# A change to a kernel

A Trainium2 kernel in Tile. Each change is traced through the code before it is run; then its result is given, and at the end why.

## The inputs

From the reference program:

~~~python
D_MODEL = 1024
BATCH = 1
SEQ = 256
DEPTH = 1
ATT_HEADS = 8
ATT_KV_HEADS = 2
ATT_HEAD_DIM = 64
ATT_GROUP = ATT_HEADS // ATT_KV_HEADS
WINDOW = 128
BLOCK = 128
ML_HEADS = 4
ML_HEAD_DIM = 128
ML_CHUNK = 64
CONV_WIDTH = 4
MEM_LEN = 256
X_HEADS = 4
X_HEAD_DIM = 128
N_GROUPS = 4
EXPERTS_PER_GROUP = 8
N_EXPERTS = N_GROUPS * EXPERTS_PER_GROUP
TOP_K = 2
D_EXPERT = 512
MOE_BLOCK = 128
EPS = 1e-6
ATT_Q = ATT_HEADS * ATT_HEAD_DIM
ATT_KV = ATT_KV_HEADS * ATT_HEAD_DIM
ML_W = ML_HEADS * ML_HEAD_DIM
MIX_WIDTH = ATT_Q + ML_W
IN_SPLITS = [ATT_Q, ATT_KV, ATT_KV, 2 * ML_W, ML_W, ML_W, 2 * ML_HEADS]
IN_COLS = sum(IN_SPLITS)
IN_OFFSETS = [int(v) for v in np.cumsum(IN_SPLITS)[:-1]]
DEPTH_2 = 2
N_MIXERS = 4
D_FF = 2816
REL_BUCKETS = 32
REL_MAX_DIST = 2048
REL_HEADS = 8
A_HEADS = 8
A_HEAD_DIM = D_MODEL // A_HEADS
IDX_HEADS = 8
IDX_DIM = 64
TOPK_MAX = 256
Q_BLOCK = 128
A_IN = 3 * D_MODEL + IDX_HEADS * IDX_DIM + IDX_DIM + IDX_HEADS
B_CHUNK = 128
B_GROUPS = 8
def setup_inputs(seed=0):
    out = dict(first_inputs(seed))
    for name, value in second_inputs(seed + 1).items():
        if name != "x":
            out[name + "_2"] = value
    return out
def setup_inputs(seed=0):
    import zlib
    import numpy as np
    out = dict(_drawn_inputs(seed))
    spreads = {}
    factors = {'norm_cross': 8.0,
     'norm_mem': 4.162,
     'b_router_group': 16.131,
     'b_router_expert': 4.452,
     'b_b_in_2': 4.06,
     'b_ln_g_2': 3.416,
     'b_ln_b_2': 8.0,
     'norm_ffn': 3.106,
     'b_b_sp_2': 3.334}
    for name, (base, spread) in spreads.items():
        noise = np.random.default_rng([zlib.crc32(name.encode()), seed]).standard_normal(out[name].shape)
        drawn = base * np.exp(spread * noise) if base else spread * noise
        out[name] = __import__('jax').numpy.asarray(drawn.astype(out[name].dtype))
    for name, factor in factors.items():
        out[name] = (out[name] * factor).astype(out[name].dtype)
    return out
~~~

## The kernel

This version passes the check below. Parts that the changes do not touch are left out, as marked.

~~~python
import math
from contextlib import ExitStack
import numpy as np
import concourse.bass as bass
import concourse.tile as tile
from concourse import mybir
F32 = mybir.dt.float32
F32R = mybir.dt.float32r
I32 = mybir.dt.int32
AF = mybir.ActivationFunctionType
ALU = mybir.AluOpType
AX = mybir.AxisListType
PSUM = bass.MemoryType.PSUM
DRAM = bass.MemoryType.DRAM
P = 128
S = 256
NT = 2
D = 1024
KD = 8
DFF = 2816
EPS = 1e-6
NEG = -1.0e30
R_RAW = 2
R_W = 3
WIDE = True
WIDE2 = True
FINE = 6
# ... lines 28 to 37 stand in the diff
            ("norm_ffn", 8), ("conv_b", 8), ("conv_w", 32), ("norm_g_2", 48), ("norm_final", 8))
VEC = {}
_r = 0
for _n, _k in VEC_ROWS:
    VEC[_n] = _r
    _r += _k
NVEC = _r
# ... lines 45 to 51 stand in the diff
    vec = np.concatenate([given[n].reshape(-1, P) for n, _ in VEC_ROWS], 0)
    def rows(w):
        return w.reshape(KD, P, -1).transpose(1, 0, 2).reshape(P, -1)
    def wide(v):
        return np.broadcast_to(v.reshape(1, -1), (P, v.size))
    rw = np.concatenate([given["w_router_group"][0], given["w_router_expert"][0]], 1)
# ... lines 58 to 73 stand in the diff
    j = np.arange(P)[None, :]
    j2 = np.arange(2 * P)[None, :]
    f = np.float32
    ident = (p == j).astype(f)
    tri_inc = (p <= j).astype(f)
    tri_str = (p < j).astype(f)
    tril = (p >= j).astype(f)
# ... lines 81 to 94 stand in the diff
    me = REL_BUCKETS // 2
    df = np.maximum(d, 1).astype(f)
    large = me + (np.log(df / f(me)) / f(math.log(REL_MAX_DIST / me)) * f(REL_BUCKETS - me)).astype(np.int32)
    large = np.minimum(large, REL_BUCKETS - 1)
# ... lines 99 to 105 stand in the diff
        for stage in stages:
            self.starts.update(range(len(self.pieces), len(self.pieces) + FINE))
            self.stage, self.open = stage, False
            if stage == "moe":
                self.moe()
            elif stage in ("f00", "f01", "f10", "f11"):
                i, j = int(stage[1]), int(stage[2])
                for c in range(0, DFF, 256):
                    self.a(w["ffn_w_in_2"][i, j], (c, 256), (DFF + c, 256))
                self.o(w["ffn_w_out_2"][i, j], DFF // P)
            elif hasattr(self, stage):
                getattr(self, stage)()
    def add(self, kk, n, *parts, pair=False, place=None):
        i = len(self.pieces)
        self.pieces.append((kk, n, parts, pair))
        if self.open and place is None and i >= FINE:
            key, at, members = self.loads[-1]
            members.append(i)
            self.open = False
        else:
            key = self.stage
            self.loads.append((key, self.size.get(key, 0) if place is None else place, [i]))
# ... lines 128 to 133 left out
    def a(self, w, *cols, place=None):
        for kp in range(2):
# ... lines 136 to 144 left out
    def o(self, w, K):
        self.starts.update(range(len(self.pieces), len(self.pieces) + FINE_O))
        for half in range(2):
            for k0 in range(0, K, 4):
                kk = min(4, K - k0)
# ... lines 150 to 165 left out
    def moe(self):
        def down(e):
            for kp in range(2):
                self.add(2, 1024, (self.w["w_e_down"][0, e][kp * 256:kp * 256 + 256], 0, 1024),
                         place=None if kp else (e * 3 + 2) * P * 4096)
# ... lines 171 to 195 left out
    def packed(self):
        out = {"w_" + k: np.empty(n, np.float32) for k, n in self.size.items()}
        for key, place, members in self.loads:
            width, at = sum(self.cols(i) for i in members), 0
            rows = out["w_" + key][place:place + P * width].reshape(P, width)
            for i in members:
                kk, n, parts, _ = self.pieces[i]
# ... lines 203 to 207 left out
class Net:
    def __init__(self, ctx, tc, io, plan):
        self.tc, self.nc, self.io = tc, tc.nc, io
        nc = self.nc
        self.uid = 0
        self.rel = None
        self.nrm, self.nxt, self.after = None, None, None
# ... lines 215 to 217 left out
        self.free, self.raws, self.more = [self.rawp] * R_RAW, {}, None
        self.sm = ctx.enter_context(tc.tile_pool(name="sm", bufs=2, side="right"))
        self.xtp = ctx.enter_context(tc.tile_pool(name="xt", bufs=1))
        self.whp = ctx.enter_context(tc.tile_pool(name="wh", bufs=R_W))
        self.wlp = ctx.enter_context(tc.tile_pool(name="wl", bufs=R_W))
        self.ps = ctx.enter_context(tc.tile_pool(name="ps", bufs=2, space=PSUM))
# ... lines 224 to 234 left out
        for pk, pt in ((PACK0, p0), (PACK1, p1), (PACK2, p2)):
# ... lines 236 to 239 left out
        self.ident, self.vecT, self.causal, self.distm = v["ident"], v["vecT"], v["causal"], v["distm"]
# ... lines 241 to 244 left out
    def g(self, name, off, k):
        c = VEC[name] + off + k
        return self.vecT[:, c:c + 1]
    def n(self, s):
        self.uid += 1
        return f"{s}{self.uid}"
    def acc(self):
        return self.ps.tile([P, 512], F32, name=self.n("acc"), tag="acc", bufs=4)
    def ptr(self):
        return self.ps.tile([P, 512], F32, name=self.n("ptr"), tag="tr", bufs=2)
    def pmi(self):
        return self.ps.tile([P, 512], F32, name=self.n("pmi"), tag="mi", bufs=2)
    def t(self, pool, shape, tag, bufs=1, dt=F32):
        return pool.tile(list(shape), dt, name=self.n(tag), tag=tag, bufs=bufs)
    def bcast(self, dst, row):
        self.nc.gpsimd.dma_start(dst, bass.AP(tensor=row.tensor, offset=row.offset,
                                              ap=[[0, P]] + [list(a) for a in row.ap]))
# ... lines 262 to 273 left out
        kk, n, _, pair = self.plan.pieces[i]
# ... lines 275 to 277 left out
        hi = self.whp.tile([P, 2048], F32R, name=self.n("wh"), tag="wh")
        lo = self.wlp.tile([P, 2048], F32R, name=self.n("wl"), tag="wl")
# ... lines 280 to 295 left out
    def piece(self, kk, n, look=True):
        i = self.at
        self.at += 1
        assert self.plan.pieces[i][:2] == (kk, n), (i, self.plan.pieces[i][:2], kk, n)
        if look or i >= self.prepared:
            self.ahead(i)
        return self.done.pop(i)
# ... lines 303 to 307 left out
    def fetch_more(self):
        while self.fetched < len(self.plan.loads):
            if self.more is not None and self.plan.loads[self.fetched][0] not in ("cross", "moe"):
                self.free = [pool for pool in self.free if pool is not self.more]
            if not self.free:
                break
            self.fetch(self.fetched)
            self.fetched += 1
    def mm3(self, ps, ah, al, bh, bl, start, stop):
        mm = self.nc.tensor.matmul
        mm(ps, ah, bh, start=start, stop=False)
        mm(ps, ah, bl, start=False, stop=False)
        mm(ps, al, bh, start=False, stop=stop)
    def split(self, hi, lo, src):
        self.nc.scalar.copy(hi, src)
        self.nc.vector.tensor_tensor(lo, src, hi.bitcast(F32), ALU.subtract)
# ... lines 324 to 349 left out
    def rstd(self, ss, n, ncol=2):
        nc = self.nc
        v = self.sm.tile([P, NT], F32, name=self.n("rv"), tag="rv", bufs=2)
        if ncol == 2:
            nc.vector.tensor_tensor(v, ss[:, :, 0], ss[:, :, 1], ALU.add)
            src = v
        else:
            src = ss[:, :, 0]
        nc.vector.tensor_scalar(v, src, 1.0 / n, EPS, op0=ALU.mult, op1=ALU.add)
        return self.rsqrt(v)
    def transp(self, src, k0, hi, lo, d0, nk, g=None, wide=False):
        nc = self.nc
        for k in range(nk):
# ... lines 363 to 367 left out
            else:
                gc = self.g(g[0], g[1], k) if isinstance(g, tuple) else g[:, k:k + 1]
# ... lines 370 to 372 left out
    def xt(self, pool=None, bufs=1):
        pool = pool or self.xtp
        return (pool.tile([P, KD, S], F32R, name=self.n("xh"), tag="xh", bufs=bufs),
                pool.tile([P, KD, S], F32R, name=self.n("xl"), tag="xl", bufs=bufs))
# ... lines 377 to 380 left out
    def norm_half(self, half):
# ... lines 382 to 386 left out
        if name == "norm_ffn":
            xT = hi.bitcast(F32)
            for k in range(k0, k0 + 4):
# ... lines 390 to 398 left out
                rw = self.v["rw"].rearrange("p (k n) -> p k n", k=KD)
# ... lines 400 to 408 left out
        if half == 1:
            self.nrm = (hi, lo, self.rstd(ss, D))
    def norm_T(self, name, off):
        if self.nrm is None:
# ... lines 413 to 418 left out
    def rows_of(self, pool, rstd):
        nc = self.nc
        dg = self.t(pool, [P, NT, P], "rdg")
        for t in range(NT):
            nc.vector.tensor_scalar(dg[:, t], self.ident, rstd[:, t:t + 1], None, op0=ALU.mult)
        pr = self.pmi()[:, :S]
        nc.tensor.matmul(pr, self.ones, dg.rearrange("p t s -> p (t s)"), start=True, stop=True)
        rB = self.t(pool, [P, S], "rB")
        nc.scalar.copy(rB, pr)
        return rB
    def norm2_start(self, pool, off):
        nc = self.nc
        gg = self.t(self.sm, [P, KD], "gg", 1)
        a, b = VEC["norm_final"], VEC["norm_g_2"] + off
        nc.vector.tensor_tensor(gg, self.vecT[:, a:a + KD], self.vecT[:, b:b + KD], ALU.mult)
        gb = self.t(pool, [P, D], "gb")
        self.bcast(gb, self.io["norm_final"])
        self.n2 = gg, gb, self.t(self.sm, [P, NT, 2], "ss", 2), self.t(self.sm, [P, NT, 2], "ss2", 1)
    def norm2_half(self, half):
        nc = self.nc
        gg, gb, s1, s2 = self.n2
        if half == 0:
            self.nrm = self.xt()
        hi, lo = self.nrm[:2]
        cs = slice(half * 512, half * 512 + 512)
        self.transp(self.x, half * 4, hi, lo, half * 4, 4, gg[:, half * 4:half * 4 + 4], WIDE2)
        self.stats(self.x[:, :, cs], s1, half)
        for t in range(NT):
            nc.vector.tensor_tensor(self.x[:, t, cs], self.x[:, t, cs], gb[:, cs], ALU.mult)
        self.stats(self.x[:, :, cs], s2, half)
        if half == 0:
            return
        r1 = self.rstd(s1, D)
# ... lines 452 to 455 left out
        nc.vector.tensor_scalar(v, v, 1.0 / D, EPS, op0=ALU.mult, op1=ALU.add)
# ... lines 457 to 461 left out
    def norm2_T(self):
        (hi, lo, r), self.nrm, self.nxt = self.nrm, None, self.after
        for t in range(NT):
            for half in range(2):
                cs = slice(half * 512, half * 512 + 512)
                self.nc.vector.tensor_scalar(self.x[:, t, cs], self.x[:, t, cs], self.r1[:, t:t + 1], None,
                                             op0=ALU.mult)
        return hi, lo, r
    def projA(self, xt, n, evac, mid=None):
        acc = [self.acc() for _ in range(NT)]
        for kp in range(2):
            wh, wl = self.piece(4, n)
            for k in range(4):
                kk = kp * 4 + k
                for t in range(NT):
                    tt = slice(t * P, t * P + P)
# ... lines 478 to 483 left out
    def projB(self, xt, evac, n=256):
        wh, wl = self.piece(KD, n)
        for j in range(n // P):
            cs = slice(j * P, j * P + P)
# ... lines 488 to 491 left out
    def outproj(self, hi, lo, K, scale, mid=None, end=None):
        nc = self.nc
        for half in range(2):
            cs = slice(half * 512, half * 512 + 512)
            acc = [self.acc() for _ in range(NT)]
            def step(k, t, wh, wl):
                tt = slice(t * P, t * P + P)
# ... lines 499 to 505 left out
            for k0 in range(0, stop, 4):
                kk = min(4, K - k0)
                wh, wl = self.piece(kk, 512)
# ... lines 509 to 515 left out
            if stop < K:
                w = [self.piece(min(4, K - k0), 512) for k0 in range(stop, K, 4)]
                for t in range(NT):
                    for k in range(stop, K):
                        wh, wl = w[(k - stop) // 4]
# ... lines 521 to 530 left out
    def final_norm(self, pool, row, out):
        nc = self.nc
        gb = self.t(pool, [P, D], "gb")
# ... lines 534 to 536 left out
        def end(half, t):
            cs = slice(half * 512, half * 512 + 512)
# ... lines 539 to 552 left out
    def ffn(self, off, i, j, first=False, dp=None, last=None):
        nc, io = self.nc, self.io
        hi, lo, rstd = self.norm2_T() if first else self.norm_T("norm_g_2", off)
        KF = DFF // P
        with self.tc.tile_pool(name=self.n("ffn"), bufs=1) as pool:
# ... lines 558 to 581 left out
        nc, io = self.nc, self.io
        with self.tc.tile_pool(name="mix", bufs=1) as pool:
# ... lines 584 to 724 left out
        nc.scalar.activation(e, e, AF.Exp, scale=-1.0)
# ... lines 726 to 768 left out
        nc.scalar.activation(em, em, AF.Exp, scale=-1.0)
# ... lines 770 to 822 left out
    def cross(self):
        nc, io = self.nc, self.io
        hi, lo, rstd = self.norm_T("norm_cross", 0)
        with self.tc.tile_pool(name="cross", bufs=1) as pool:
# ... lines 827 to 833 left out
            mv = self.t(pool, [P, NT, 512], "mv")
# ... lines 835 to 837 left out
            for t in range(NT):
# ... lines 839 to 841 left out
                for h0 in range(0, 4, 2):
                    ps = self.pmi()
# ... lines 844 to 849 left out
                    for i in range(2):
                        h = h0 + i
                        nc.scalar.activation(p[:, h], pv[:, i], AF.Exp, bias=mx[:, h:h + 1], scale=sc[:, t:t + 1],
# ... lines 853 to 857 left out
                for c in range(2):
                    pt = self.ptr()
                    for h in range(4):
                        nc.tensor.transpose(pt[:, h * P:(h + 1) * P], p[:, h, c * P:(c + 1) * P], self.ident)
                    v = pt.rearrange("p (h s) -> p h s", h=4)
                    (nc.scalar.copy if c == 0 else nc.vector.tensor_copy)(pT[:, c, :, t * P:(t + 1) * P], v)
            self.projA(self.memT, 512, lambda t, ps: nc.scalar.copy(mv[:, t], ps))
            for h in range(4):
                po = self.pmi()[:, :S]
                for c in range(2):
                    nc.tensor.matmul(po, mv[:, c, h * P:(h + 1) * P], pT[:, c, h], start=c == 0, stop=c == 1)
                self.split(oh[:, h], ol[:, h], po)
            self.outproj(oh, ol, 4, 1.0)
# ... lines 871 to 889 stand in the diff
            nc.vector.tensor_copy(lT, self.lp)
# ... lines 891 to 901 stand in the diff
                return self.t(pool, [P, NT, n], tag) if n > 1 else self.t(pool, [P, NT], tag)
            def wide(v, n):
                return v[:, :, None].to_broadcast([P, NT, n])
            lg = rt("rlg", 36)
            for t in range(NT):
                nc.vector.scalar_tensor_tensor(lg[:, t], lp[:, t], rstd[:, t:t + 1], rb, op0=ALU.mult, op1=ALU.add)
            gl, el = lg[:, :, 0:4], lg[:, :, 4:36]
            def first(v, mx, idx, n, tag):
# ... lines 910 to 919 left out
            gi = least(first(gl, [gm[:, t:t + 1] for t in range(NT)], g4, 4, "rg"), "rgi")
            off = rt("roff", 4)
            for t in range(NT):
                nc.vector.tensor_scalar(off[:, t], g4, gi[:, t:t + 1], 1.0, op0=ALU.is_equal, op1=ALU.subtract)
            me = rt("rme", NE)
            nc.vector.scalar_tensor_tensor(me.rearrange("p t (g e) -> p t g e", g=4),
                                           off[:, :, :, None].to_broadcast([P, NT, 4, 8]), -NEG,
# ... lines 927 to 930 left out
            q1 = first(me, [m8[:, t, 0:1] for t in range(NT)], g32, NE, "r1")
# ... lines 932 to 937 left out
            G, A1, A2 = rt("rG", NE), rt("rA1", NE), rt("rA2", NE)
# ... lines 939 to 949 left out
            pos = self.t(pool, [P, 2, NT], "rpos")
# ... lines 951 to 954 left out
            for t in range(NT):
                for i, a in enumerate((A1, A2)):
                    jk = self.t(pool, [P, NE], "rjk", 4)
                    nc.vector.scalar_tensor_tensor(jk, a[:, t], 1.0, rk[:, t], op0=ALU.mult, op1=ALU.mult,
                                                   accum_out=pos[:, i, t:t + 1])
            Go = self.t(pool, [P, NT, NE], "rGo")
            flag = self.t(pool, [P, 1], "rflag", 1, I32)
            tm = rt("rtm", NE)
            def weights():
                ge = rt("rge", 4)
                nc.vector.tensor_tensor(ge, gl, wide(gm, 4), ALU.subtract)
# ... lines 966 to 968 left out
                nc.vector.tensor_tensor(ex, m8[:, :, 1], m8[:, :, 0], ALU.subtract)
# ... lines 970 to 973 left out
                nc.vector.tensor_tensor(G, A1, wide(p1, NE), ALU.mult)
                nc.vector.tensor_tensor(tm, A2, wide(p2, NE), ALU.mult)
                nc.vector.tensor_tensor(G, G, tm, ALU.add)
            def count_over():
                nc.vector.scalar_tensor_tensor(Go, ov, 2.0 ** -20, G, op0=ALU.mult, op1=ALU.mult)
                cnt = self.t(pool, [P, 1], "rcnt")
                nc.vector.scalar_tensor_tensor(tm, A.bitcast(F32), 2.0 ** -20, ov, op0=ALU.mult, op1=ALU.mult, accum_out=cnt)
                fp = self.pmi()[:, :1]
                nc.tensor.matmul(fp, self.ones, cnt, start=True, stop=True)
# ... lines 983 to 1077 stand in the diff
            for i, _ in enumerate(prep(0)):
                if i == 0:
# ... lines 1080 to 1117 stand in the diff
                nc.vector.tensor_tensor(xs, xsh[:, t].bitcast(F32), xsl[:, t].bitcast(F32), ALU.add)
# ... lines 1119 to 1130 stand in the diff
                        r = rows(e, wi, slice(k0, k0 + 2))
                        for k in range(k0, k0 + 2):
                            for t in range(NT):
# ... lines 1134 to 1180 stand in the diff
        nc.gpsimd.dma_start(oneh, io["c_rel"])
        tab = self.t(pool, [REL_BUCKETS, 8], "atab")
        nc.gpsimd.dma_start(tab, io["rel_table_2"])
        scr = dp.tile([8, 384], F32, name="ascr")
        self.rel = dp.tile([P, 8 * 384], F32, name="ascr2")
        def run():
            ps = self.pmi()[:8, :384]
# ... lines 1188 to 1191 left out
            self.bcast(self.rel, scr.rearrange("h i -> (h i)"))
        return run
    def mixer_a(self):
        nc, io = self.nc, self.io
        with self.tc.tile_pool(name="ma", bufs=1) as pool, self.tc.tile_pool(name="mad", bufs=1, space=DRAM) as dp:
            oh, ol = self.xt(pool)
            lgs = [self.t(pool, [P, 8, P], "alg0"), self.t(pool, [P, 8, S], "alg1")]
            if self.rel is None:
                self.rel_rows(pool, dp)()
            a = self.rel[:, :]
# ... lines 1202 to 1204 left out
            hi, lo, rstd = self.norm_T("norm_g_2", 8)
            xt = (hi, lo)
            rB = self.rows_of(pool, rstd)
# ... lines 1208 to 1308 left out
    def mixer_b(self):
        nc, io = self.nc, self.io
        H = 3072
        with self.tc.tile_pool(name="mb", bufs=1) as pool:
# ... lines 1313 to 1350 left out
            mv = self.t(pool, [P, NT, 2], "mvr")
# ... lines 1352 to 1357 left out
            def upper(g):
                cs = slice(g * 384, (g + 1) * 384)
# ... lines 1360 to 1362 left out
                for kp in range(2):
                    wh, wl = self.piece(4, 384)
                    for k in range(4):
                        kk = kp * 4 + k
                        for t in range(NT):
                            tt = slice(t * P, t * P + P)
# ... lines 1369 to 1373 left out
            def norm_v(g):
                cs = slice(g * 384, (g + 1) * 384)
# ... lines 1376 to 1380 left out
            def spatial(g, u):
                cs = slice(g * 384, (g + 1) * 384)
# ... lines 1383 to 1386 left out
            def turned(u):
                yh = self.t(pool, [P, 3, S], "yTh", 2, F32R)
                yl = self.t(pool, [P, 3, S], "yTl", 2, F32R)
                self.transp(u, 0, yh, yl, 0, 3)
                return yh, yl
            def lower(g, y, half):
                wh, wl = self.piece(3, 512)
                for k in range(3):
                    for t in range(NT):
                        tt = slice(t * P, t * P + P)
                        self.mm3(out[half][t], y[0][:, k, tt], y[1][:, k, tt], wh[:, k], wl[:, k],
# ... lines 1398 to 1413 left out
            for half in range(2):
                c2 = slice(half * 512, half * 512 + 512)
                lower(7, y, half)
                for t in range(NT):
                    nc.vector.tensor_tensor(self.x[:, t, c2], out[half][t], self.x[:, t, c2], ALU.add)
            if self.nxt:
                self.norm_half(1)
STAGES = ("mix", "cross", "moe", "fin1", "f00", "ma", "f01", "f10", "mb", "f11", "fin2")
NORMS = {"mix": ("norm_mix", 0), "cross": ("norm_cross", 0), "moe": ("norm_ffn", 0), "ma": ("norm_g_2", 8),
         "f01": ("norm_g_2", 16), "f10": ("norm_g_2", 24), "mb": ("norm_g_2", 32), "f11": ("norm_g_2", 40)}
# ... lines 1424 to 1440 stand in the diff
                elif s == "ma":
                    net.mixer_a()
                elif s == "f01":
                    net.ffn(16, 0, 1)
                elif s == "f10":
                    net.ffn(24, 1, 0)
                elif s == "mb":
                    net.mixer_b()
                elif s == "f11":
                    net.ffn(40, 1, 1, last=(io["final_g_2"], out) if following == "fin2" else None)
        if stages[-1] != "fin2":
            for t in range(NT):
                tc.nc.sync.dma_start(out[t * P:(t + 1) * P], net.x[:, t])
_INS = ["x", "mem", "norm_mix", "w_in", "b_gates", "conv_w", "conv_b", "att_sinks", "norm_att_out", "norm_ml_out",
        "w_out", "norm_cross", "norm_mem", "w_cq", "w_ckv", "w_co", "norm_ffn", "w_router_group", "b_router_group",
        "w_router_expert", "b_router_expert", "w_e_gate", "w_e_up", "w_e_down", "norm_final", "norm_g_2",
        "final_g_2", "ffn_w_in_2", "ffn_w_out_2", "rel_table_2", "a_w_in_2", "a_w_out_2", "b_w_in_2", "b_b_in_2",
        "b_ln_g_2", "b_ln_b_2", "b_w_sp_2", "b_b_sp_2", "b_w_out_2"]
STREAMED = ("w_in", "w_out", "w_cq", "w_ckv", "w_co", "w_e_gate", "w_e_up", "w_e_down", "ffn_w_in_2", "ffn_w_out_2",
            "a_w_in_2", "a_w_out_2", "b_w_in_2", "b_w_out_2")
def kernel(**inputs):
# ... lines 1462 to 1464 left out
    given = {n: np.ascontiguousarray(inputs[n]) for n in _INS}
    given["x"] = given["x"].reshape(S, D)
    given["mem"] = given["mem"].reshape(S, D)
# ... lines 1468 to 1472 left out
    arrays, io = {}, {}
    for name, a in given.items():
        arrays[f"in_{name}_dram"] = a
        io[name] = nc.dram_tensor(f"in_{name}_dram", a.shape, mybir.dt.from_np(a.dtype), kind="ExternalInput").ap()
# ... lines 1477 to 1481 left out
~~~

## The check

Each version is built for the chip and then run in the instruction-level simulator with its race detector on. The run must end, and the outputs must be finite and agree with the reference within bounds. A version can fail by a data race, a semaphore race, a deadlock, NaN or inf, wrong values, a read of memory that it has not written, or a refusal by the build. The simulator fills memory that was never written with NaN and refuses most reads of bytes that still belong to an earlier tile. Tile gives a tile its slot at its first write; tiles of one tag take their slots in the order in which the code first writes them, while other ready work may be reordered; a deadlock over slots is found when the kernel is built. The race detector takes semaphore waits and drains, with what follows from them, as order. Queue order serves between TensorE's matmuls and transposes, except in the row-tile case below; on another engine it does not order a compute instruction's write after an earlier compute instruction's read, whatever the distance. It also counts as data races, when nothing orders them, two engines on one PSUM bank and 32-partition quadrant, reads included; two matmuls from different row tiles of one tiling mode into one bank and quadrant; and two Pool instructions in which different Q7 cores both read or both write the same 16 partitions, the cores being counted from each operand's start partition. A wait on an engine's compute instruction covers its earlier compute instructions. Most reads of SBUF or PSUM bytes last written under another tensor's name are refused, padding included.

## Change 1, to the kernel above

~~~diff
--- before.py
+++ after.py
@@ -28,10 +28,11 @@
 FINE_O = 2
 NE = 32
 DE = 512
-CAP = 42
-EPB = 3
-NB = (NE + EPB - 1) // EPB
-NSLOT = NB * P
+CAP = 32
+EPB = 2
+NB = NE // EPB
+GE = 4
+MORE = 2
 REL_BUCKETS = 32
 REL_MAX_DIST = 2048
 VEC_ROWS = (("norm_mix", 8), ("norm_att_out", 4), ("norm_ml_out", 4), ("norm_cross", 8), ("norm_mem", 8),
@@ -45,7 +46,7 @@
 PACK0 = (("ident", P), ("vecT", NVEC))
 PACK1 = (("bg", 8), ("sink", 8), ("distm", 2 * P), ("causal", 2 * P),
          ("tri", 3 * P))
-PACK2 = (("rw", KD * 36), ("rb", 36), ("base", NE), ("m3", EPB), ("g4", 4), ("g32", NE))
+PACK2 = (("rw", KD * 36), ("rb", 36), ("base", NE), ("m2", EPB), ("fold", EPB * CAP), ("g4", 4), ("g32", NE))
 def layout(given):
     f = np.float32
     c = constants()
@@ -58,16 +59,15 @@
     one = {"ident": c["ident"], "vecT": vec.T, "bg": wide(given["b_gates"]),
            "sink": wide(given["att_sinks"]), "distm": c["distm"], "causal": c["causal"], "tri": c["tri"]}
     two = {"rw": rows(rw), "rb": wide(np.concatenate([given["b_router_group"][0], given["b_router_expert"][0]])),
-           "base": c["base"], "m3": c["m3"], "g4": c["g4"], "g32": c["g32"]}
+           "base": c["base"], "m2": c["m2"], "fold": c["fold"], "g4": c["g4"], "g32": c["g32"]}
     out = {k: v for k, v in given.items() if k not in ("b_gates", "att_sinks", "b_router_group", "b_router_expert",
                                                        "w_router_group", "w_router_expert", "conv_w", "conv_b",
                                                        "norm_mix", "norm_att_out", "norm_ml_out", "norm_cross",
-                                                       "norm_mem", "norm_ffn", "norm_g_2")}
+                                                       "norm_mem", "norm_g_2")}
     out["pack0"] = np.concatenate([one[n] for n, _ in PACK0], 1).astype(f)
     out["pack1"] = np.concatenate([one[n] for n, _ in PACK1], 1).astype(f)
     out["pack2"] = np.concatenate([two[n] for n, _ in PACK2], 1).astype(f)
     out["c_rel"] = c["rel"]
-    out["c_esel"] = c["esel"]
     return {k: np.ascontiguousarray(v) for k, v in out.items()}
 def constants():
     p = np.arange(P)[:, None]
@@ -81,14 +81,10 @@
     dist = (p + P - j2).astype(f)
     distm = np.where((dist >= 0) & (dist < P), dist, -NEG).astype(f)
     causal = np.where(dist >= 0, 0.0, NEG).astype(f)
-    e = np.arange(NE)
-    base = np.broadcast_to(((e // EPB) * P + (e % EPB) * CAP).astype(f), (P, NE))
-    m3 = np.stack([((p[:, 0] >= i * CAP) & (p[:, 0] < (i + 1) * CAP)) for i in range(EPB)], 1).astype(f)
-    esel = np.zeros((P, NB, NE), f)
-    for b in range(NB):
-        for i in range(EPB):
-            if b * EPB + i < NE:
-                esel[i * CAP:(i + 1) * CAP, b, b * EPB + i] = 1.0
+    base = np.broadcast_to((np.arange(NE) * CAP).astype(f), (P, NE))
+    m2 = np.stack([p[:, 0] // (2 * CAP) == i for i in range(EPB)], 1).astype(f)
+    fold = np.concatenate([(p == 2 * CAP * i + j[:, :CAP]) | (p == 2 * CAP * i + CAP + j[:, :CAP])
+                           for i in range(EPB)], 1).astype(f)
     g4 = np.broadcast_to(np.arange(4, dtype=f) - 4, (P, 4))
     g32 = np.broadcast_to(np.arange(NE, dtype=f) - NE, (P, NE))
     d = np.maximum(255 - np.arange(384), 0)
@@ -99,7 +95,7 @@
     bucket = np.where(d < me, d, large)
     onehot = (np.arange(REL_BUCKETS)[:, None] == bucket[None, :]).astype(f)
     return {"ident": ident, "tri": np.concatenate([tri_inc, tri_str, tril], 1), "distm": distm, "causal": causal,
-            "base": base, "m3": m3, "g4": g4, "g32": g32, "esel": esel.reshape(P, NB * NE), "rel": onehot}
+            "base": base, "m2": m2, "fold": fold, "g4": g4, "g32": g32, "rel": onehot}
 class Plan:
     def __init__(self, w, stages):
         self.w, self.pieces, self.loads, self.load_of, self.starts, self.size = w, [], [], {}, set(), {}
@@ -871,19 +867,19 @@
     def moe(self, norm2=None):
         nc, io = self.nc, self.io
         with self.tc.tile_pool(name="moe", bufs=1) as pool:
-            for q in ("xh", "xl"):
-                self.t(pool, [P, KD, S], q, 1, F32R)
-            for tag, shape, bufs in (("ehh", [P, 4, P], 2), ("ehl", [P, 4, P], 2), ("ST", [P, S], 4)):
-                self.t(pool, shape, tag, bufs, F32R)
-            self.fetch_more()
+            hs = [self.t(pool, [P, 4, P], q, 1, F32R) for q in ("eh0", "eh1")]
             mv = self.v
-            base, m3, rb = mv["base"], mv["m3"], mv["rb"]
+            base, rb = mv["base"], mv["rb"]
             g4, g32 = mv["g4"], mv["g32"]
-            esel = self.t(pool, [P, NB, NE], "esel")
-            nc.gpsimd.dma_start(esel, io["c_esel"].rearrange("p (b e) -> p b e", b=NB))
-            iota = self.t(pool, [P, S], "iota")
-            nc.gpsimd.iota(iota, pattern=[[1, S]], base=0, channel_multiplier=0,
+            iota = self.t(pool, [P, P], "iota")
+            nc.gpsimd.iota(iota, pattern=[[1, P]], base=0, channel_multiplier=0,
                            allow_small_or_imprecise_dtypes=True)
+            xsh = self.t(pool, [P, NT, D], "xsh", 1, F32R)
+            xsl = self.t(pool, [P, NT, D], "xsl", 1, F32R)
+            gb = self.t(pool, [P, D], "gb", 1)
+            self.bcast(gb, io["norm_ffn"][0])
+            for h in hs:
+                nc.gpsimd.memset(h.bitcast(F32), 0.0)
             xT, _, rstd = self.norm_T("norm_ffn", 0)
             xT = xT.bitcast(F32)
             lT = self.t(pool, [36, S], "lT")
@@ -891,11 +887,10 @@
             lp = self.ptr()[:, :72].rearrange("p (t n) -> p t n", t=NT)
             for t in range(NT):
                 nc.tensor.transpose(lp[:, t], lT[:, t * P:(t + 1) * P], self.ident[:36, :36])
-            xsh = self.t(pool, [P, NT, D], "xsh", 1, F32R)
-            xsl = self.t(pool, [P, NT, D], "xsl", 1, F32R)
             for t in range(NT):
                 xs = self.t(pool, [P, D], "xs", 1)
-                nc.scalar.activation(xs, self.x[:, t], AF.Copy, scale=rstd[:, t:t + 1])
+                nc.gpsimd.tensor_tensor(xs, self.x[:, t], gb, ALU.mult)
+                nc.scalar.activation(xs, xs, AF.Copy, scale=rstd[:, t:t + 1])
                 nc.scalar.copy(xsh[:, t], xs)
                 nc.gpsimd.tensor_tensor(xsl[:, t], xs, xsh[:, t].bitcast(F32), ALU.subtract)
             def rt(tag, n):
@@ -983,95 +978,111 @@
                 nc.vector.tensor_copy(flag, fp)
             st = {}
             def prep(grp):
-                nblk = min(2, NB - 2 * grp)
-                ns = nblk * P
-                Sg = self.t(pool, [P, NT, S], "Sg", 2, F32R)
+                Sg = self.t(pool, [P, NT, P], "Sg", 2, F32R)
                 for t in range(NT):
                     pp = pos[:, :, t]
                     if grp:
                         pp = self.t(pool, [P, 2], "rpp", 2)
-                        nc.vector.tensor_scalar(pp, pos[:, :, t], float(-grp * S), None, op0=ALU.add)
-                    s1 = self.t(pool, [P, S], "s1", 1)
+                        nc.vector.tensor_scalar(pp, pos[:, :, t], float(-grp * P), None, op0=ALU.add)
+                    s1 = self.t(pool, [P, P], "s1", 1)
                     nc.vector.tensor_scalar(s1, iota, pp[:, 0:1], None, op0=ALU.is_equal)
                     nc.vector.scalar_tensor_tensor(Sg[:, t], iota, pp[:, 1:2], s1, op0=ALU.is_equal, op1=ALU.add)
-                xb = self.xt(pool if grp % 2 else None)
-                st[grp] = (Sg, xb)
+                xb = self.xtp.tile([P, KD, S], F32R, name=self.n("xb"), tag="xl" if grp % 2 else "xh")
+                st[grp] = xb
                 for k in range(KD):
-                    pt = (self.pmi if grp == 0 and k % 2 else self.ptr)()[:, :ns]
-                    i = 0
+                    pt = (self.pmi if grp == 0 and k % 2 else self.ptr)()[:, :S]
+                    for part, src in enumerate((xsh, xsl)):
+                        for t in range(NT):
+                            nc.tensor.matmul(pt[:, part * P:(part + 1) * P], src[:, t, k * P:(k + 1) * P], Sg[:, t],
+                                             start=t == 0, stop=t == NT - 1)
+                    nc.scalar.copy(xb[:, k].rearrange("p (e a s) -> p e a s", a=2, s=CAP),
+                                   pt.rearrange("p (a e s) -> p e a s", a=2, s=CAP))
+                    yield
+                for b in range(grp * 2, grp * 2 + 2):
+                    o = (b % 2) * EPB * CAP
+                    two = self.t(pool, [P, NT, P], "two", 1)
                     for t in range(NT):
-                        for src in (xsh, xsl):
-                            nc.tensor.matmul(pt, src[:, t, k * P:(k + 1) * P], Sg[:, t, :ns], start=i == 0,
-                                             stop=i == 3)
-                            i += 1
-                    gc = self.g("norm_ffn", 0, k)
-                    nc.scalar.activation(xb[0][:, k, :ns], pt, AF.Copy, scale=gc)
-                    nc.vector.scalar_tensor_tensor(xb[1][:, k, :ns], pt, gc, xb[0][:, k, :ns].bitcast(F32),
-                                                   op0=ALU.mult, op1=ALU.subtract)
-                    yield
-                for b in range(grp * 2, grp * 2 + nblk):
-                    sl = slice((b % 2) * P, (b % 2) * P + P)
+                        nc.vector.tensor_copy(two[:, t].rearrange("p (e a s) -> p e a s", a=2, s=CAP),
+                                              Sg[:, t, o:o + EPB * CAP].bitcast(F32).rearrange("p (e s) -> p e s", e=EPB)
+                                              [:, :, None, :].to_broadcast([P, EPB, 2, CAP]))
                     pt = self.ptr()
                     for t in range(NT):
-                        nc.tensor.transpose(pt[:, t * P:(t + 1) * P], Sg[:, t, sl].bitcast(F32), self.ident)
-                    ST = self.t(pool, [P, S], "ST", 4, F32R)
+                        nc.tensor.transpose(pt[:, t * P:(t + 1) * P], two[:, t], self.ident)
+                    ST = self.t(pool, [P, S], "ST", 5)
                     nc.scalar.copy(ST, pt[:, :S])
-                    pg = self.ptr()[:, :NE]
+                    pg = self.ptr()[:, :EPB]
                     for t in range(NT):
-                        nc.tensor.matmul(pg, Sg[:, t, sl].bitcast(F32), G[:, t], start=t == 0, stop=t == 1)
-                    gcol = self.t(pool, [P, 1], "gcol", 4)
-                    jk2 = self.t(pool, [P, NE], "rjk2", 2)
-                    nc.vector.scalar_tensor_tensor(jk2, pg, 1.0, esel[:, b], op0=ALU.mult, op1=ALU.mult,
+                        nc.tensor.matmul(pg, two[:, t], G[:, t, b * EPB:b * EPB + EPB], start=t == 0, stop=t == NT - 1)
+                    gcol = self.t(pool, [P, 1], "gcol", 5)
+                    jk2 = self.t(pool, [P, EPB], "rjk2", 2)
+                    nc.vector.scalar_tensor_tensor(jk2, pg, 1.0, mv["m2"], op0=ALU.mult, op1=ALU.mult,
                                                    accum_out=gcol)
                     st["b", b] = (ST, gcol)
                     yield
-            back = []
-            def gathered(b, hf, yb):
-                yh, yl = back[-1][1:]
-                gcol = st["b", b][1]
-                nc.scalar.activation(yh[:, hf], yb[hf], AF.Copy, scale=gcol)
-                nc.vector.scalar_tensor_tensor(yl[:, hf], yb[hf], gcol, yh[:, hf].bitcast(F32),
-                                               op0=ALU.mult, op1=ALU.subtract)
-            def spread(hf):
+            back, todo = [], []
+            def spread(blocks, hf, t):
                 cs = slice(hf * 512, hf * 512 + 512)
-                for t in range(NT):
-                    pu = self.ptr()
-                    tt = slice(t * P, t * P + P)
-                    for n, (ST, yh, yl) in enumerate(back):
-                        nc.tensor.matmul(pu, ST[:, tt], yh[:, hf], start=n == 0, stop=False)
-                        nc.tensor.matmul(pu, ST[:, tt], yl[:, hf], start=False, stop=n == len(back) - 1)
-                    nc.vector.tensor_tensor(self.x[:, t, cs], pu, self.x[:, t, cs], ALU.add)
-            def down(e, hh, hl):
-                b = e // EPB
-                exps = [q for q in range(b * EPB, b * EPB + EPB) if q < NE]
-                if e == exps[0]:
+                pu = self.ptr()
+                for n, (ST, y) in enumerate(blocks):
+                    nc.tensor.matmul(pu, ST[:, t * P:(t + 1) * P], y[:, hf], start=n == 0, stop=n == len(blocks) - 1)
+                nc.vector.tensor_tensor(self.x[:, t, cs], pu, self.x[:, t, cs], ALU.add)
+            def up(e, w, xb):
+                ps = self.acc()
+                for kp in range(2):
+                    wh, wl = self.piece(4, 512)
+                    for k in range(4):
+                        kk = kp * 4 + k
+                        nc.tensor.matmul(ps, xb[:, kk], wh[:, k], start=kk == 0, stop=False)
+                        nc.tensor.matmul(ps, xb[:, kk], wl[:, k], start=False, stop=kk == KD - 1)
+                sb = self.t(pool, [P, 512], "eg" + str(w), 2)
+                nc.scalar.copy(sb, ps)
+                return sb
+            def act(e, gu):
+                ph = self.ptr()[:, :8 * CAP].rearrange("p (w k s) -> p w k s", w=2, k=4)
+                fold = mv["fold"][:, (e % EPB) * CAP:(e % EPB + 1) * CAP]
+                for w in range(2):
+                    for k in range(4):
+                        nc.tensor.matmul(ph[:, w, k], gu[w][:, k * P:(k + 1) * P], fold, start=True, stop=True)
+                sg = self.t(pool, [P, 4, CAP], "esg", 2)
+                nc.scalar.activation(sg, ph[:, 0], AF.Silu)
+                nc.vector.tensor_tensor(sg, ph[:, 1], sg, ALU.mult)
+                h, o = hs[e % EPB], (e % EPB) * 2 * CAP
+                nc.scalar.copy(h[:, :, o:o + CAP], sg)
+                nc.vector.tensor_tensor(h[:, :, o + CAP:o + 2 * CAP], sg, h[:, :, o:o + CAP].bitcast(F32), ALU.subtract)
+            def down(e):
+                b, h = e // EPB, hs[e % EPB]
+                first, end = e % EPB == 0, e % EPB == EPB - 1
+                if first:
                     st["y"] = [self.pmi() for _ in range(2)]
-                    back.append((st["b", b][0],) + tuple(self.t(pool, [P, 2, 512], q, 2, F32R) for q in ("yh", "yl")))
                 yb = st["y"]
                 w = [self.piece(2, 1024, False) for _ in range(2)] if e == NE - 1 else None
                 def part(kk, hf, wh, wl):
                     cs = slice(hf * 512, hf * 512 + 512)
-                    self.mm3(yb[hf], hh[:, kk], hl[:, kk], wh[:, kk % 2, cs], wl[:, kk % 2, cs],
-                             e == exps[0] and kk == 0, e == exps[-1] and kk == 3)
-                if e < NE - 1:
+                    nc.tensor.matmul(yb[hf], h[:, kk], wh[:, kk % 2, cs], start=first and kk == 0, stop=False)
+                    nc.tensor.matmul(yb[hf], h[:, kk], wl[:, kk % 2, cs], start=False, stop=end and kk == 3)
+                def gathered(hf):
+                    nc.scalar.activation(back[-1][1][:, hf], yb[hf], AF.Copy, scale=st["b", b][1])
+                if end:
+                    back.append((st["b", b][0], self.t(pool, [P, 2, 512], "y" + str(b % 2), 2)))
+                if w is None:
                     for kp in range(2):
                         wh, wl = self.piece(2, 1024)
                         for k in range(2):
                             for hf in range(2):
                                 part(kp * 2 + k, hf, wh, wl)
-                    if e == exps[-1]:
+                    if end:
                         for hf in range(2):
-                            gathered(b, hf, yb)
+                            gathered(hf)
                         if b % 2:
-                            for hf in range(2):
-                                spread(hf)
+                            todo.extend((tuple(back), hf, t) for hf in range(2) for t in range(NT))
                             back.clear()
                     return
                 for hf in range(2):
                     for kk in range(4):
                         part(kk, hf, *w[kk // 2])
-                    gathered(b, hf, yb)
-                    spread(hf)
+                    gathered(hf)
+                    for t in range(NT):
+                        spread(back, hf, t)
                     if norm2 is not None:
                         self.norm2_half(hf)
                     self.ahead(self.at - 2 + hf)
@@ -1080,38 +1091,40 @@
                     weights()
                 elif i == KD:
                     count_over()
-            pend = None
-            gen = iter(())
-            for e in range(NE):
-                if e == 0:
-                    self.overflow(pool, flag, xsh, xsl, Go)
-                b = e // EPB
-                grp = b // 2
-                if e == grp * 2 * EPB + 2 and grp + 1 < (NB + 1) // 2:
-                    gen = prep(grp + 1)
-                sl = slice((b % 2) * P, (b % 2) * P + P)
-                xb = st[grp][1]
-                h = self.expert_up(pool, e, (xb[0][:, :, sl], xb[1][:, :, sl]), m3[:, e % EPB:e % EPB + 1])
+            self.overflow(pool, flag, xsh, xsl, Go)
+            gen, pend = iter(()), None
+            for e in range(NE + 1):
+                if e < NE:
+                    grp = e // GE
+                    if e % GE == 0 and e + GE < NE:
+                        gen = prep(grp + 1)
+                    o = (e % GE) // EPB * P
+                    xb = st[grp][:, :, o:o + P]
+                    gate = up(e, 0, xb)
                 if pend is not None:
-                    down(*pend)
-                pend = (e,) + h
-                last = e == min(NE, (grp + 1) * 2 * EPB) - 1
+                    act(e - 1, pend)
+                if e < NE:
+                    pend = gate, up(e, 1, xb)
+                elif norm2 is not None:
+                    while todo:
+                        spread(*todo.pop(0))
+                    self.norm2_start(pool, norm2)
+                if e:
+                    down(e - 1)
+                if todo:
+                    spread(*todo.pop(0))
                 for i, _ in enumerate(gen):
-                    if i >= 2 and not last:
+                    if i >= 2 and e % GE < GE - 1:
                         break
-            if norm2 is not None:
-                self.norm2_start(pool, norm2)
-            down(*pend)
     def overflow(self, pool, flag, xsh, xsl, Go):
         nc, io, tc = self.nc, self.io, self.tc
         rv = nc.values_load(flag[0:1, 0:1], min_val=0, max_val=2 * S)
         with tc.If(rv > 0):
             xs = self.t(pool, [P, D], "xs", 1)
-            xT = [self.t(pool, [P, 2, 512], "yl", 2, F32R).bitcast(F32).rearrange("p a (b s) -> p (a b) s", b=2)
-                  for _ in range(2)]
+            xT = [self.t(pool, [P, 2, 512], "y0", 2).rearrange("p a (b s) -> p (a b) s", b=2) for _ in range(2)]
             wm = io["w_moe"].rearrange("(e i p k n) -> e i p k n", e=NE, i=3, p=P, n=512)
             def rows(e, i, ks):
-                w = self.t(pool, [P, 2, 512], "yh", 2, F32R).bitcast(F32)
+                w = self.t(pool, [P, 2, 512], "y1", 2)
                 nc.sync.dma_start(w, wm[bass.ds(e, 1), i, :, ks].rearrange("o p k n -> p (o k) n"))
                 return w
             for t in range(NT):
@@ -1119,12 +1132,11 @@
                 for k in range(KD):
                     pt = self.ptr()[:, :P]
                     nc.tensor.transpose(pt, xs[:, k * P:(k + 1) * P], self.ident)
-                    nc.vector.tensor_scalar(xT[k // 4][:, k % 4, t * P:(t + 1) * P], pt, self.g("norm_ffn", 0, k), None,
-                                            op0=ALU.mult)
+                    nc.vector.tensor_copy(xT[k // 4][:, k % 4, t * P:(t + 1) * P], pt)
             with tc.For_i(0, NE, 1) as e:
                 gc = self.t(pool, [P, NT], "ogc", 1)
                 nc.vector.tensor_copy(gc[:, :, None], Go[:, :, bass.ds(e, 1)])
-                hs = []
+                hTs = []
                 gu = [[self.acc() for _ in range(NT)] for _ in range(2)]
                 for wi in range(2):
                     for k0 in range(0, KD, 2):
@@ -1134,47 +1146,24 @@
                                 nc.tensor.matmul(gu[wi][t], xT[k // 4][:, k % 4, t * P:(t + 1) * P], r[:, k - k0],
                                                  start=k == 0, stop=k == KD - 1)
                 for t in range(NT):
-                    sg = self.t(pool, [P, 512], "esg", 2)
-                    nc.scalar.activation(sg, gu[0][t], AF.Silu)
-                    h = self.t(pool, [P, 512], "eh", 2)
-                    nc.vector.tensor_tensor(h, gu[1][t], sg, ALU.mult)
+                    h = self.t(pool, [P, 512], "eg0", 2)
+                    nc.scalar.activation(h, gu[0][t], AF.Silu)
+                    nc.vector.tensor_tensor(h, gu[1][t], h, ALU.mult)
                     pt = self.ptr()
                     for k in range(4):
                         nc.tensor.transpose(pt[:, k * P:(k + 1) * P], h[:, k * P:(k + 1) * P], self.ident)
-                    hT = self.t(pool, [P, 4, P], "ehh", 2, F32R).bitcast(F32)
+                    hT = self.t(pool, [P, 512], "eg1", 2).rearrange("p (k s) -> p k s", k=4)
                     nc.vector.tensor_copy(hT, pt.rearrange("p (k s) -> p k s", k=4))
-                    hs.append(hT)
+                    hTs.append(hT)
                 for hf in range(2):
                     cs = slice(hf * 512, hf * 512 + 512)
                     r = [rows(e, 2, slice(k0 * 2 + hf, k0 * 2 + hf + 3, 2)) for k0 in (0, 2)]
                     for t in range(NT):
                         py = self.pmi()
                         for k in range(4):
-                            nc.tensor.matmul(py, hs[t][:, k], r[k // 2][:, k % 2], start=k == 0, stop=k == 3)
+                            nc.tensor.matmul(py, hTs[t][:, k], r[k // 2][:, k % 2], start=k == 0, stop=k == 3)
                         nc.vector.scalar_tensor_tensor(self.x[:, t, cs], py, gc[:, t:t + 1], self.x[:, t, cs],
                                                        op0=ALU.mult, op1=ALU.add)
-    def expert_up(self, pool, e, xb, mcol):
-        nc, io = self.nc, self.io
-        gu = []
-        for name in ("w_e_gate", "w_e_up"):
-            ps = self.acc()
-            for kp in range(2):
-                wh, wl = self.piece(4, 512)
-                for k in range(4):
-                    kk = kp * 4 + k
-                    self.mm3(ps, xb[0][:, kk], xb[1][:, kk], wh[:, k], wl[:, k], kk == 0, kk == KD - 1)
-            gu.append(ps)
-        sg = self.t(pool, [P, 512], "esg", 2)
-        nc.scalar.activation(sg, gu[0], AF.Silu)
-        h = self.t(pool, [P, 512], "eh", 2)
-        nc.vector.scalar_tensor_tensor(h, gu[1], mcol, sg, op0=ALU.mult, op1=ALU.mult)
-        pt = self.ptr()
-        for k in range(4):
-            nc.tensor.transpose(pt[:, k * P:(k + 1) * P], h[:, k * P:(k + 1) * P], self.ident)
-        hh = self.t(pool, [P, 4, P], "ehh", 2, F32R)
-        hl = self.t(pool, [P, 4, P], "ehl", 2, F32R)
-        self.split(hh, hl, pt.rearrange("p (k s) -> p k s", k=4))
-        return hh, hl
     def rel_rows(self, pool, dp):
         nc, io = self.nc, self.io
         oneh = self.t(pool, [REL_BUCKETS, 384], "aoneh")
@@ -1424,17 +1413,22 @@
 def body(tc, io, out, plan, stages=STAGES):
     with ExitStack() as ctx:
         net = Net(ctx, tc, io, plan)
-        with ExitStack() as first:
+        with ExitStack() as first, ExitStack() as more:
             for s, following in zip(stages, stages[1:] + (None,)):
                 net.after = NORMS.get(following)
                 if s == "mix":
-                    net.keep = first.enter_context(tc.tile_pool(name="keep", bufs=1, side="right"))
+                    net.keep = first.enter_context(tc.tile_pool(name="keep", bufs=1))
                     net.mix()
                 elif s == "cross":
+                    if following == "moe":
+                        net.more = more.enter_context(tc.tile_pool(name="more", bufs=MORE, side="right"))
+                        net.free += [net.more] * MORE
+                        net.fetch_more()
                     net.cross()
                     first.close()
                 elif s == "moe":
                     net.moe(0 if following == "fin1" else None)
+                    more.close()
                 elif s == "f00":
                     net.ffn(0, 0, 0, "fin1" in stages,
                             ctx.enter_context(tc.tile_pool(name="rel", bufs=1, space=DRAM)) if following == "ma" else None)
~~~

### Trace

1. The diff, hunk by hunk.
 - Constants: `CAP` 32, `EPB` 2, `NB` 16, `GE` 4, `MORE` 2.
 - `PACK2`: `m3` becomes `m2`, and `fold` (64 columns) is added. `esel` goes, and `norm_ffn` stays among the DRAM inputs.
 - `constants`: new `base`, `m2`, `fold`.
 - `moe` head: preallocations go. `eh0`/`eh1` are zeroed on Pool, `iota` is [P,128], and `gb` takes the gain.
 - `xs`: multiplied by `gb` on Pool, then by `rstd`.
 - `prep`: `Sg` [P,2,128], `xb` from `xtp`, new `two`, `ST` with 5 bufs.
 - `up`, `act`, `down`, `spread`: tags `eg0`/`eg1`, `esg`, `y0`/`y1`, and queue `todo`.
 - Expert loop: 33 trips.
 - `overflow`: reuses `y0`, `y1`, `eg0`, `eg1`.
 - `body`: `keep` moves to the left side, and `more` (2 buffers, right side) is open from cross to the end of moe.

2. Slot arithmetic. `base` is 32e, so group g owns slots 128g to 128g+127, and `float(-grp * P)` shifts them to 0..127. For group 7, expert 31 gives 992-896 = 96, ending at 127. The overflow test against `CAP` is in unprinted lines. The printed slot map agrees with `CAP`.

3. Does the hi/lo interleave match? `pt` columns are (a 2, e 4, s 32) = 256. The copy writes `xb` as (e, a, s), so expert pair 0 takes columns 0..127 and pair 1 takes 128..255. `o = (e % GE) // EPB * P` gives 0, 0, 128, 128. `fold` for expert i sums rows 64i+j and 64i+32+j, one hi and one lo. Each `ph[:, w, k]` is [128,32], and eight of them fill 256 columns of one bank. Each has `start=True, stop=True`, so clearing bits loses no partial sum: by the Trainium skill's PSUM page, `first_mm` clears bits and not data.

4. Are unused rows of `h` defined in `down`? `eh0` receives columns 0..63 and `eh1` columns 64..127. The rest comes from `nc.gpsimd.memset(h.bitcast(F32), 0.0)` under the same tile. The two experts of a block add into disjoint rows of `yb`, so the other rows add zero. Whether the builder objects to a bitcast memset feeding an F32R matmul is not shown by any printed line.

5. Gates and return. `two` repeats the 64 one-hot columns as (2,2,32), and the broadcast source has that shape. `pg` is [128,2], and `m2` picks row//64. Hi and lo rows get the same gate, and `ST` sends both to the token, which adds them. This matches.

6. Generator and slots. `prep` yields 8+2 times: trips 0, 1, 2 take three each, trip 3 takes the last. `ST` of block 2 comes at e=2, block 3 at e=3, block 4 at e=6, block 5 at e=7. Block 5 is the sixth tile of five slots and needs block 0. Could that deadlock? `down(3)` runs at e=4 and queues four spreads, popped at 4, 5, 6 and 7. The pop at e=7 precedes that trip's generator, so block 0's last reader is already emitted. `y0` of block 4 appears at e=10, after block 0's reads end at 7. The last generator starts at e=24 since 24+4 < 32, and `todo` is empty by e=31.

7. `xb` slots. Even groups use tag `xh`, odd ones `xl`, one buffer each. Group 2 is first written at e=4, after `up(3, ...)` at e=3. `norm2_half` takes both tags after `up(31)`. Tile orders these accesses.

8. Piece order is gate(e), up(e), down(e-1), as before. The last `down` takes its two pieces with `look=False`, as before. `yb` holds both `mi` buffers, while `act`, `spread` and the generators for groups above 0 use `tr`. PSUM stays at 4+2+2 banks.

9. The gain. `bcast(gb, io["norm_ffn"][0])` fills `gb` before the Pool multiply. `norm_ffn` is no longer dropped by `layout`. `overflow` copies without a gain because `xs` already has it. `norm2_start` reuses tag `gb` after its last read.

10. Pool nesting. `keep` closes on the left after `cross`'s own pool, and `more` closes on the right after moe. `fetch_more` drops `more` for loads keyed neither cross nor moe. The order of closing is a stack on both sides.

11. Does moe plus `more` fit? Persistent bytes per partition:
 - `x` 8192
 - `xt` 2×8192 = 16384
 - `wh` and `wl` 6×8192 = 49152
 - raw: a joined load is 4096 floats wide, since `place` steps `P * 4096` per matrix and `wm` reads 8×512 per partition, so 16384 each. `R_RAW` two plus `MORE` two give 65536.

 Sum 139264.

12. Moe tags: `eh` 4096, `iota` 512, `xsh`/`xsl` 16384, `gb` 4096, `lT` 1024, `xs` 4096, `Sg` 2048, `s1` 512, `two` 1024, `ST` 5120, `eg0`/`eg1` 8192, `esg` 1024, `y0`/`y1` 16384. Sum 64512, running total 203776.

13. Constants: pack0 about 264 columns, pack1 912, pack2 288+36+32+2+64+4+32 = 458. That is 1634 columns, 6536 bytes. `ones`, taken as [P,P], is 512. Total about 210824.

14. Printed router tags: `rlg` 288, `rme` 256, `rG`/`rA1`/`rA2` 768, `rjk` 512, `rGo` 256, `rtm` 256, and small ones near 480 with 32-byte padding. That is about 2816, reaching about 213640 before `sm` and the unprinted router tiles.

15. The limit: the Trainium skill's SBUF page gives 224 KiB active less 16 KiB descriptor scratch on trn2, so about 212,800 bytes. The total is about 800 bytes over, and unprinted tiles only add. The old version by the same count is 106496 + 86400 + 7048 + 2816 = 202760, which fits. The difference is 32768 for `more` against about 21900 saved in moe.

16. What could overturn this: the raw tile's own line and the constants' pool are not printed. If pack1 were released or a raw slot were smaller, the sum would fit.

17. Weighing. Indices, slots, reuse and accumulation close in steps 2 to 10. The space sum in steps 11 to 15 exceeds the limit by a narrow margin and would be met first, at the build. The forecast is a refusal for lack of space, with real doubt because the margin rests on unprinted allocations.

Verdict before the run: the build refuses it (chance of passing: 45 in 100).

### Result

The version was refused by the build.

~~~text
ValueError: Not enough space for pool "moe" with 68.375 kb per partition, max_allocated=0 in MemoryType.SB. There was 62.21875 kb per partition left
  Pool allocated at kernel.py:869
  line 1473, in kernel: body(tc, io, out, plan)
  line 1414, in body: with ExitStack() as ctx:
~~~

## Trying a fix

Steps 11 to 15 found this shortage. The message sets 68.375 kb wanted for "moe" against 62.21875 kb left: 6.15625 kb, or 6304 bytes, are missing. A repair must free that much; tags `xs` and `gb`, 4096 bytes each, can share idle `y1` and `y0` buffers.

~~~diff
--- before.py
+++ after.py
@@ -428,5 +428,5 @@
         a, b = VEC["norm_final"], VEC["norm_g_2"] + off
         nc.vector.tensor_tensor(gg, self.vecT[:, a:a + KD], self.vecT[:, b:b + KD], ALU.mult)
-        gb = self.t(pool, [P, D], "gb")
+        gb = self.t(pool, [P, D], "y0", 2)
         self.bcast(gb, self.io["norm_final"])
         self.n2 = gg, gb, self.t(self.sm, [P, NT, 2], "ss", 2), self.t(self.sm, [P, NT, 2], "ss2", 1)
@@ -877,5 +877,5 @@
             xsh = self.t(pool, [P, NT, D], "xsh", 1, F32R)
             xsl = self.t(pool, [P, NT, D], "xsl", 1, F32R)
-            gb = self.t(pool, [P, D], "gb", 1)
+            gb = self.t(pool, [P, D], "y0", 2)
             self.bcast(gb, io["norm_ffn"][0])
             for h in hs:
@@ -889,5 +889,5 @@
                 nc.tensor.transpose(lp[:, t], lT[:, t * P:(t + 1) * P], self.ident[:36, :36])
             for t in range(NT):
-                xs = self.t(pool, [P, D], "xs", 1)
+                xs = self.t(pool, [P, D], "y1", 2)
                 nc.gpsimd.tensor_tensor(xs, self.x[:, t], gb, ALU.mult)
                 nc.scalar.activation(xs, xs, AF.Copy, scale=rstd[:, t:t + 1])
@@ -1121,5 +1121,5 @@
         rv = nc.values_load(flag[0:1, 0:1], min_val=0, max_val=2 * S)
         with tc.If(rv > 0):
-            xs = self.t(pool, [P, D], "xs", 1)
+            xs = self.t(pool, [P, D], "y1", 2)
             xT = [self.t(pool, [P, 2, 512], "y0", 2).rearrange("p a (b s) -> p (a b) s", b=2) for _ in range(2)]
             wm = io["w_moe"].rearrange("(e i p k n) -> e i p k n", e=NE, i=3, p=P, n=512)
~~~

The pool shrinks by 8 kb to 60.375 kb, under the 62.21875 kb left. The early `gb` and `xs` end before the overflow and block 0. The later `gb` takes block 12's `y0` buffer, whose spreads are emitted first; block 14 keeps the other, and block 15 uses `y1`. In the overflow, `xs` ends before the first `rows`. The main risk is a fault that the refusal hid, in a later pool or in the new expert path. Chance of passing: 77 in 100.

The patched version passed the check.

The run confirms that the pool fits and that the shared tags build and run without a race or deadlock; the patched version was not run on a chip. It cures the fault by freeing 8192 bytes, where `gb` alone would free only 4096. The prefetch pool stays whole. Given up is the separate buffer of the later `gb`, whose load now waits for block 12's spreads. No run tested a hunk alone.

## Why change 1 failed

A pool's tags, each at its widest tile and times its `bufs`, must fit beside every pool still open. The rule is the builder's, over the partition budget that step 15 takes from the Trainium skill's SBUF page. Before the change `more` did not exist, so moe could be larger and still fit. The change closes `more` only after `net.moe(...)`, and `gb` and `xs` each keep a tag of their own in moe's pool; both tags were there before, `gb` through `norm2_start`.

On a chip. The build refuses this version, so no program exists and nothing reaches a chip.

The trace in hindsight. Steps 11 to 15 decided it. Two figures are false, and harmless: step 15 charges the old version 7048 bytes for packs and `ones`, but the old `PACK2` has 395 columns, so that part is 6796; and its 2816 counts the new `rjk2` and `gcol`, where the old ones need 160 bytes more, so the old total is about 202,670. The other sums recount: 64512 for the printed moe tags, 6536 for the packs, 213640 against about 212,800, so about 800 over.

The build shows a larger shortage. Moe needs 70016 bytes, against the 64512 + 2816 = 67328 visible, and 63712 are left, against about 212,800 - 146312, or about 66,500. The gaps, 2688 and about 2,800, are left to `sm` and to tiles not printed, as step 14 allowed.

Steps 11 to 14 rested on left-out lines for the raw slot, the constants' pool and the small router tiles. The result settles step 16's doubt: whatever was unseen did not make enough room. The refusal left the slots and values of steps 2 to 10 untested. The patched version's pass then supports their verdict on slots and values, and the build's acceptance settles step 4's doubt about the bitcast memset. It does not show that the overflow branch was taken.

To carry over. When a change holds an extra prefetch pool open across a stage, add up in bytes that stage's tags times their `bufs` beside everything still open, and treat small unprinted tiles as pushing the sum up only.
